# A change to a kernel

A Trainium2 kernel in raw Bass for eight cores. Each change is traced through the code before it is run; then its result is given, and at the end why.

## The inputs

From the reference program:

~~~python
D_MODEL = 1024
BATCH = 8
SEQ = 2048
DEPTH = 1
ATTN_WIDTH = 512
HEAD_DIM = 64
N_DIFF_HEADS = ATTN_WIDTH // (2 * HEAD_DIM)
CONV_WIDTH = 512
CONV_KERNEL = 31
N_BUCKETS = 32
MAX_DISTANCE = 128
Q_BLOCK = 128
LN_EPS = 1e-5
DEEPNORM_ALPHA = (2.0 * DEPTH) ** 0.25
DEEPNORM_BETA = (8.0 * DEPTH) ** -0.25
D_IN = 4 * ATTN_WIDTH + 3 * CONV_WIDTH + 2 * D_MODEL
SPLITS = (ATTN_WIDTH, 2 * ATTN_WIDTH, 3 * ATTN_WIDTH, 4 * ATTN_WIDTH,
          4 * ATTN_WIDTH + 2 * CONV_WIDTH, 4 * ATTN_WIDTH + 3 * CONV_WIDTH)
kernel_name = "hybrid_diffattn_conformer_gated_deepnorm"
def setup_inputs(seed: int = 0) -> dict:
    key = jax.random.key(seed)
    ks = jax.random.split(key, 16)
    f32 = jnp.float32
    x = jax.random.normal(ks[0], (BATCH, SEQ, D_MODEL), f32)
    w_in = jax.random.normal(ks[1], (DEPTH, D_MODEL, D_IN), f32) * D_MODEL ** -0.5
    col_scale = jnp.ones((D_IN,), f32).at[2 * ATTN_WIDTH:3 * ATTN_WIDTH].set(DEEPNORM_BETA)
    w_in = w_in * col_scale
    lambda_qk = jax.random.normal(ks[2], (DEPTH, 4, HEAD_DIM), f32) * 0.1
    subln_w = 1.0 + 0.02 * jax.random.normal(ks[3], (DEPTH, 2 * HEAD_DIM), f32)
    w_attn_proj = jax.random.normal(ks[4], (DEPTH, ATTN_WIDTH, D_MODEL), f32) * ATTN_WIDTH ** -0.5 * DEEPNORM_BETA
    conv_w = jax.random.normal(ks[5], (DEPTH, CONV_KERNEL, CONV_WIDTH), f32) * CONV_KERNEL ** -0.5
    conv_b = 0.02 * jax.random.normal(ks[6], (DEPTH, CONV_WIDTH), f32)
    conv_ln_g = 1.0 + 0.02 * jax.random.normal(ks[7], (DEPTH, CONV_WIDTH), f32)
    conv_ln_b = 0.02 * jax.random.normal(ks[8], (DEPTH, CONV_WIDTH), f32)
    w_conv_proj = jax.random.normal(ks[9], (DEPTH, CONV_WIDTH, D_MODEL), f32) * CONV_WIDTH ** -0.5 * DEEPNORM_BETA
    b_conv_proj = 0.02 * jax.random.normal(ks[10], (DEPTH, D_MODEL), f32)
    w_out = jax.random.normal(ks[11], (DEPTH, D_MODEL, D_MODEL), f32) * D_MODEL ** -0.5 * DEEPNORM_BETA
    post_ln_g = 1.0 + 0.02 * jax.random.normal(ks[12], (DEPTH, D_MODEL), f32)
    post_ln_b = 0.02 * jax.random.normal(ks[13], (DEPTH, D_MODEL), f32)
    rel_bias = 0.5 * jax.random.normal(ks[14], (N_BUCKETS, N_DIFF_HEADS), f32)
    return {"x": x, "w_in": w_in, "lambda_qk": lambda_qk, "subln_w": subln_w,
            "w_attn_proj": w_attn_proj, "conv_w": conv_w, "conv_b": conv_b,
            "conv_ln_g": conv_ln_g, "conv_ln_b": conv_ln_b, "w_conv_proj": w_conv_proj,
            "b_conv_proj": b_conv_proj, "w_out": w_out, "post_ln_g": post_ln_g,
            "post_ln_b": post_ln_b, "rel_bias": rel_bias}
~~~

## The kernel

This version passes the check below. Parts that the changes do not touch are left out, as marked.

~~~python
import math
from contextlib import ExitStack
import numpy as np
import concourse.bass as bass
import concourse.mybir as mybir
from concourse.ap import AP
from concourse.bass_utils import run_bass_kernel_spmd
F32 = mybir.dt.float32
BF16 = mybir.dt.bfloat16
AF = mybir.ActivationFunctionType
ALU = mybir.AluOpType
N_CORES = 8
SEQ = 2048
D_MODEL = 1024
CONV_K = 31
NQ = 8
LN_EPS = 1e-5
LAMBDA_INIT = 0.8 - 0.6 * math.exp(-0.3 * 0)
ALPHA = (2.0 * 1) ** 0.25
# ... lines 20 to 26 stand in the diff
        self.dma = dma
        self.deps = []
# ... lines 29 to 34 stand in the diff
        self.sig_val = 0
        self.prev_ring = None
class Sched:
    ENGS = ("pe", "act", "dve", "pool", "sp")
# ... lines 39 to 44 stand in the diff
        self.q = {e: [] for e in self.ENGS}
        self.last_write = {}
# ... lines 47 to 54 stand in the diff
            if lw is not None:
                deps.append(lw)
            deps.extend(self.readers.get(k, ()))
        for r in reads:
            lw = self.last_write.get(r)
            if lw is not None:
                deps.append(lw)
        for w in writes:
            lw = self.last_write.get(w)
            if lw is not None:
                deps.append(lw)
            deps.extend(self.readers.get(w, ()))
        for b in banks:
            lt = self.bank_last.get(b)
            if lt is not None:
                if lt.eng != eng:
                    deps.append(lt)
                op.order.append(lt)
        seen = set()
        for p in deps:
            if id(p) in seen or p is op:
                continue
            seen.add(id(p))
            op.order.append(p)
            if (not p.dma) and p.eng == eng and eng == "pe":
                continue
            p.signal = True
            op.deps.append(p)
        for r in reads:
            self.readers.setdefault(r, []).append(op)
        for w in writes:
            self.last_write[w] = op
            self.readers[w] = []
        for b in banks:
            self.bank_last[b] = op
        op.us = us if us is not None else self.DMA_US[eng] if dma else self.US[eng]
        op.pos = len(self.q[eng])
        op.fixed = self.fixed
        self.q[eng].append(op)
        return op
    def arrange(self):
        todo = {e: list(self.q[e]) for e in self.ENGS}
        done = {}
        free = {e: 0.0 for e in self.ENGS}
        lane = {"pool": 3.0, "sp": 3.0}
        out = {e: [] for e in self.ENGS}
        ready = {}
        def ready_at(op):
            t = ready.get(id(op))
            if t is None:
                t = 0.0
                for p in op.order:
                    x = done.get(id(p))
                    if x is None:
                        return None
                    if p.eng != op.eng or p.dma:
                        x += 0.13
                    if x > t:
                        t = x
# ... lines 114 to 119 stand in the diff
                cand = []
                for n, op in enumerate(todo[e][:self.AHEAD[e]]):
                    if n > 0 and op.fixed:
                        break
                    t = ready_at(op)
                    if t is not None:
                        cand.append((max(t, free[e]), op))
                choice[e] = None
                if cand:
                    first = min(c[0] for c in cand)
                    cand = [c for c in cand if c[0] <= first + 0.1]
                    choice[e] = cand[0]
            e = min((x for x in self.ENGS if choice[x] is not None), key=lambda x: choice[x][0])
            t, op = choice[e]
# ... lines 134 to 139 stand in the diff
                done[id(op)] = lane[e] + 0.7
            else:
                done[id(op)] = free[e] + (0.16 if e == "pe" else 0.05)
        self.q = out
    def emit(self):
        nc = self.nc
        with ExitStack() as es:
            sems = {}
            for e in ("pe", "act", "dve", "pool", "sp"):
                sems[("c", e)] = es.enter_context(nc.semaphore("c_" + e))
            for e in ("sp", "pool"):
                for i in range(self.RING):
                    sems[("d", e, i)] = es.enter_context(nc.semaphore("d_%s_%d" % (e, i)))
            for e in self.ENGS:
# ... lines 154 to 156 left out
                for op in self.q[e]:
                    if op.dma:
                        slot = nd % self.RING
                        op.sem_key = ("d", e, slot)
                        op.sig_val = 16 * (nd // self.RING + 1)
                        op.prev_ring = ring_last.get(slot)
                        ring_last[slot] = op
                        nd += 1
                    elif op.signal:
                        cnt += 1
                        op.sem_key = ("c", e)
                        op.sig_val = cnt
            block = es.enter_context(nc.Block())
            def run(ename):
                def body(eng):
                    waited = {}
                    for op in self.q[ename]:
                        need = {}
                        for p in op.deps:
                            if need.get(p.sem_key, 0) < p.sig_val:
                                need[p.sem_key] = p.sig_val
                        if op.dma and op.prev_ring is not None:
                            p = op.prev_ring
                            if need.get(p.sem_key, 0) < p.sig_val:
                                need[p.sem_key] = p.sig_val
                        for k, v in need.items():
                            if waited.get(k, 0) < v:
                                eng.wait_ge(sems[k], v)
                                waited[k] = v
                        ins = op.fn(eng)
                        if op.dma:
                            ins.then_inc(sems[op.sem_key], 16)
                        elif op.signal:
                            ins.then_inc(sems[op.sem_key], 1)
# ... lines 191 to 253 left out
def host_prep(inputs, T, D):
    KC = D // 128
# ... lines 256 to 290 left out
def build(T=SEQ, D=D_MODEL):
    KC = D // 128
    NTB = T // 128
    NTT = T // 512
    NH2 = D // 512
    SCALE = 64 ** -0.5
# ... lines 297 to 323 left out
    S = Sched(nc)
    A = Arena(nc, 16512, 229344)
    pdd = [nc.alloc_psum_tensor("pd%d" % i, [128, 1024], F32) for i in range(4)]
    ps = [pdd[k // 2][:, (k % 2) * 512:(k % 2) * 512 + 512] for k in range(8)]
    pd = [pdd[2], pdd[3]]
    psb = [p.bitcast(BF16) for p in ps]
    def B(i):
        return ("ps", i)
    xT = A.alloc("xT", [128, KC, T], BF16)
    oaT = A.alloc("oaT", [128, 4, T], BF16)
    upad = A.alloc("upad", [128, 4, T + 32], BF16)
    ucT = upad
# ... lines 336 to 347 left out
    hg = A.alloc("hg", [128, 4], F32)
    hb = A.alloc("hb", [128, 4], F32)
# ... lines 350 to 361 left out
    UW = 540
    NU4 = 2
    u4 = [A.alloc("u4", [128, 4, UW], BF16) for _ in range(NU4)]
    qT = [A.alloc("qT", [128, T], BF16) for _ in range(2)]
    kT = [A.alloc("kT", [128, T], BF16) for _ in range(2)]
    vaug = A.alloc("vaug", [128, NTB, 4, 130], BF16)
    ycf_off = A.p
    ycf = [A.alloc("ycf", [128, 4, 512], F32), A.alloc_at("ycf", [128, 4, 512], F32, wab_off)]
# ... lines 370 to 373 left out
    var_sb = A.alloc("var_sb", [128, 512], F32)
    rstd_c = A.alloc("rstd_c", [128, 512], F32)
    NTH = 4
    th = [A.alloc("th", [128, 512], F32) for _ in range(NTH)]
    NPT = 4
    pT2 = [A.alloc("pT", [128, 2, 512], BF16) for _ in range(NPT)]
    BT8 = A.alloc("BT8", [128, 4, 2, 128], BF16)
    epi_off = A.p
    NOB = 2
    osb = [A.alloc("osb", [128, 8, 130], F32) for _ in range(NOB)]
    rs = [A.alloc("rs", [128, 8], F32) for _ in range(NOB)]
# ... lines 385 to 389 left out
    NSGA = 4
# ... lines 391 to 404 left out
    def load_wh(h):
        s = h % 2
        S.add("pool", lambda e: e.dma_start(out=wh[s][:, :, :], in_=wh_d[h - 1]),
              writes=[("wh", s)] + [("whc", s, kk) for kk in range(4)], dma=4.9)
    def piece_wh(k):
        S.add("pool", lambda e: e.dma_start(out=wh[0][:, 2 * k:2 * k + 2, :], in_=wh0_d[k]), writes=[("whc", 0, k)], dma=1.25)
    def wh_keys(h):
        return [("wh", h % 2)] + [("whc", h % 2, k) for k in range(4)]
    def load_wab(m):
        S.add("pool", lambda e: e.dma_start(out=wab[m % 2][:, :, :], in_=wab_d[m]), writes=[("wab", m % 2)], dma=3.3)
    def load_xT(t):
        S.add("pool", lambda e: e.dma_start(out=xT[:, :, t * 512:(t + 1) * 512], in_=xt_d[t - 2]), writes=[("xT", t)], dma=6.6)
    def piece_xT(t, k):
        S.add("pool", lambda e: e.dma_start(out=xT[:, 2 * k:2 * k + 2, t * 512:(t + 1) * 512], in_=xt0_d[t][k]),
              writes=[("xTc", t, k)], dma=1.65)
    def xT_keys(t):
        return [("xT", t)] if t > 1 else [("xTc", t, k) for k in range(4)]
# ... lines 422 to 425 left out
    def piece_wv(k):
        S.add("pool", lambda e: e.dma_start(out=wv[:, 2 * k:2 * k + 2, :], in_=wv_d[k]), writes=[("wvc", k)], dma=1.65)
    for k in range(4):
        piece_xT(0, k)
        piece_wv(k)
# ... lines 431 to 442 stand in the diff
             (convw, convw_d, "convw"), (convb, convb_d, "convb"), (clng, clng_d, "clng"), (clnb, clnb_d, "clnb"),
             (bcp, bcp_d, "bcp")]
    for tt, src, key in small:
        if len(tt.shape) == 3:
            S.add("sp", (lambda tt=tt, src=src: lambda e: e.dma_start(out=tt[:, :, :], in_=src[:, :, :]))(), writes=[key], dma=3.0)
        else:
            S.add("sp", (lambda tt=tt, src=src: lambda e: e.dma_start(out=tt[:, :], in_=src))(), writes=[key], dma=3.0)
# ... lines 450 to 458 left out
    for i in range(NU4):
        S.add("dve", us=0.15, fn=lambda e, i=i: e.memset(u4[i][96:128, :, UW - 1:UW], 0.0), writes=[("u4z", i)])
    def setup():
        S.add("dve", us=0.15, fn=lambda e: e.memset(relb[32:33, :], 1.0), writes=["relb1"])
        for h in range(4):
            S.add("dve", us=0.2, fn=(lambda h=h: lambda e: e.tensor_copy(lhsg[h][:, :], relb[:, h:h + 1].to_broadcast([33, 128])))(),
                  reads=["relb", "relb1"], writes=[("lhsg", h)])
        S.add("dve", us=0.17, fn=lambda e: e.tensor_scalar(out=subw8[:, :], in0=subw8[:, :], scalar1=0.5 * (1.0 - LAMBDA_INIT), scalar2=None,
                                               op0=ALU.mult), reads=["subw8"], writes=["subw8"])
        S.add("dve", us=0.17, fn=lambda e: e.tensor_tensor(out=lamp[:, 0:64], in0=lamt[:, 0:64], in1=lamt[:, 64:128], op=ALU.mult),
              reads=["lamt"], writes=["lamp0"])
        S.add("dve", us=0.17, fn=lambda e: e.tensor_tensor(out=lamp[:, 64:128], in0=lamt[:, 128:192], in1=lamt[:, 192:256], op=ALU.mult),
              reads=["lamt"], writes=["lamp1"])
        S.add("dve", us=0.17, fn=lambda e: e.reduce_sum(out=lams[:, 0:1], in_=lamp[:, 0:64], axis=mybir.AxisListType.X),
              reads=["lamp0"], writes=["lams0"])
        S.add("dve", us=0.17, fn=lambda e: e.reduce_sum(out=lams[:, 1:2], in_=lamp[:, 64:128], axis=mybir.AxisListType.X),
              reads=["lamp1"], writes=["lams1"])
        S.add("act", us=0.17, fn=lambda e: e.activation(out=lams[:, 2:4], in_=lams[:, 0:2], func=AF.Exp), reads=["lams0", "lams1"],
              writes=["lams2"])
        S.add("dve", us=0.17, fn=lambda e: e.scalar_tensor_tensor(out=neglam[:, :], in0=lams[:, 3:4], scalar=-LAMBDA_INIT, in1=lams[:, 2:3],
                                                      op0=ALU.add, op1=ALU.subtract), reads=["lams2"], writes=["neglam"])
    def late_tables():
        S.add("dve", us=0.2, fn=lambda e: e.tensor_scalar(out=convw[:, :, :], in0=convw[:, :, :], scalar1=0.5, scalar2=None, op0=ALU.mult),
              reads=["convw"], writes=["convw"])
        S.add("dve", us=4.4, fn=lambda e: e.tensor_tensor(out=w4[:, :, :, :].rearrange("p g q c -> p (g q) c"),
                                               in0=eye32[:, :].unsqueeze(1).to_broadcast([128, 16 * NQ, 32]),
                                               in1=convw[:, :, :].rearrange("p g q -> p (g q)").unsqueeze(2).to_broadcast([128, 16 * NQ, 32]),
                                               op=ALU.mult),
              reads=[("eye32", q) for q in range(4)] + ["convw"], writes=["w4"])
        for dst, src, key, fac in ((hg, clng, "clng", 0.5), (hb, clnb, "clnb", 0.5), (qg, clng, "clng", 0.25), (qb, clnb, "clnb", 0.25)):
            S.add("dve", us=0.17, fn=lambda e, dst=dst, src=src, fac=fac: e.tensor_scalar(out=dst[:, :], in0=src[:, :], scalar1=fac, scalar2=None,
                                                                              op0=ALU.mult), reads=[key], writes=["clnf"])
    def do(f, *a):
        return lambda: f(*a)
# ... lines 493 to 496 left out
    def copy_on(eng, out, in_):
        if eng == "act":
            return lambda e: e.copy(out=out, in_=in_)
        return lambda e: e.tensor_copy(out, in_)
# ... lines 501 to 510 left out
    def qk_unit(which, h, t, bank, eng):
        mm_fm(wh[h % 2], 0 if which == "qT" else 128, t, bank, wh_keys(h))
        sink_qk(qT if which == "qT" else kT, which, h, t, bank, eng)
    pcount = [0]
    def rot_bank():
        pcount[0] += 1
        return 4 + (pcount[0] - 1) % 4
    def v_unit(n):
        bank = rot_bank()
        def mm(e):
            ins = None
            for c in range(KC):
                ins = e.matmul(ps[bank][:, :], xT[:, c, n * 128:(n + 1) * 128], wv[:, c, :], start=(c == 0), stop=(c == KC - 1))
            return ins
        S.add("pe", us=1.73, fn=mm, reads=wv_keys + xT_keys(n // 4), banks=[B(bank)])
        sink_v(n, bank)
    def sink_v(n, bank):
        eng = evac_engine()
# ... lines 529 to 531 left out
    def flush_bt8():
        while bt8_pending:
            bt8_pending.pop(0)()
    def g_step(h):
        gb = 2 + h % 2
        S.add("pe", us=0.95, fn=lambda e: e.matmul(ps[gb][:, 0:384], lhsg[h][:, :], ohs[:, :], start=True, stop=True),
              reads=[("lhsg", h), "ohs"], banks=[B(gb)])
        S.add("dve", us=0.17, fn=lambda e: e.tensor_copy(grep[h % 2][:, 383:384], ps[gb][:, 382:383]), writes=[("gfar", h % 2)], banks=[B(gb)])
        S.add("dve", lambda e: e.tensor_scalar(out=grep[h % 2][:, 0:383], in0=ps[gb][:, 0:383], scalar1=grep[h % 2][:, 383:384], scalar2=None,
                                               op0=ALU.subtract), reads=[("gfar", h % 2)], writes=[("grep", h % 2)], banks=[B(gb)])
        S.add("sp", lambda e: e.dma_start(out=gscr.ap()[h * 128:(h + 1) * 128, :], in_=grep[h % 2][:, :]),
              reads=[("grep", h % 2), ("gfar", h % 2)], writes=[("gscr", h)], dma=5.0)
        for dist in range(2):
            src = AP(gscr, h * 128 * 384 + dist * 128 + 127, [[383, 128], [1, 128]])
            S.add("sp", (lambda src=src, dist=dist: lambda e: e.dma_start(out=btf[2 * h + dist][:, :], in_=src))(), reads=[("gscr", h)],
                  writes=[("btf", 2 * h + dist)], dma=5.0)
            bt8_pending.append((lambda dist=dist: lambda: S.add(
                "dve", lambda e: e.tensor_scalar(out=BT8[:, h, dist, :], in0=btf[2 * h + dist][:, :], scalar1=8.0, scalar2=None, op0=ALU.mult),
                reads=[("btf", 2 * h + dist)], writes=[("BT8", h, dist)]))())
    thc = [0]
    th_busy = set()
    def next_th():
        for k in range(NTH):
            i = (thc[0] + k) % NTH
            if i not in th_busy:
                break
        assert i not in th_busy
        thc[0] = i + 1
# ... lines 560 to 571 stand in the diff
            S.add("dve", lambda e: e.scalar_tensor_tensor(out=sga[s][:, :], in0=th[i][:, :], scalar=1.0, in1=ps[bank][:, :],
                                                          op0=ALU.add, op1=ALU.mult),
                  reads=[("th", i)], writes=[("sga", s)], banks=[B(bank)])
        return i, fin
    def ga_unit(h, t):
        mm_fm(wh[h % 2], 256, t, FB, wh_keys(h))
        later(1, sink_ga(h, t, FB)[1])
    for t in range(2):
        tok = slice(t * 512, (t + 1) * 512)
        acc = [(4 + n, (lambda c, n=n: xT[:, c, t0 + n * 128:t0 + (n + 1) * 128]), (lambda c: wv[:, c, :]), "wvc") for n in range(4)
               for t0 in (t * 512,)]
        acc += [(1 + i, (lambda c, i=i: wh[0][:, c, i * 128:(i + 1) * 128]), (lambda c, tok=tok: xT[:, c, tok]), "whc") for i in range(3)]
        for k in range(4):
            for bank, left_, right, wk in acc:
                def mm0(e, k=k, bank=bank, left_=left_, right=right):
                    ins = None
                    for c in (2 * k, 2 * k + 1):
                        ins = e.matmul(ps[bank][:, :], left_(c), right(c), start=(c == 0), stop=(c == KC - 1))
                    return ins
                S.add("pe", us=0.43, fn=mm0, reads=[("xTc", t, k), ("wvc", k) if wk == "wvc" else ("whc", 0, k)], banks=[B(bank)])
        for n in range(4):
            sink_v(4 * t + n, 4 + n)
# ... lines 594 to 608 stand in the diff
    def later(k, f):
        late.append((cur_step[0] + k, f))
    def run_late(upto):
        while True:
            due = [x for x in late if x[0] <= upto]
            if not due:
                return
            x = min(due, key=lambda y: y[0])
            late.remove(x)
            x[1]()
    bth = {}
    def b_unit(m, t):
        i = next_th()
# ... lines 622 to 628 stand in the diff
        bank = rot_bank()
        mm_fm(wab[m % 2], 128, t, bank, [("wab", m % 2)])
        S.add("dve", lambda e: e.scalar_tensor_tensor(out=upad[:, m, 30 + t * 512:30 + (t + 1) * 512], in0=th[i][:, :], scalar=1.0,
                                                      in1=ps[bank][:, :], op0=ALU.add, op1=ALU.mult),
              reads=[("th", i)], writes=[("u", m, t), ("ut", m, t)], banks=[B(bank)])
    u4c = [0]
    u4slot = {}
    def load_u4(t, cc):
        sl = u4c[0] % NU4
        u4c[0] += 1
        u4slot[(t, cc)] = sl
        for gl in range(4):
            for sh in range(4):
                w = UW if sh < 3 else UW - 1
                S.add("sp", lambda e, gl=gl, sh=sh, w=w: e.dma_start(
                    out=u4[sl][32 * sh:32 * sh + 32, gl, 0:w],
# ... lines 645 to 651 stand in the diff
        def cv(e):
            ins = None
            for q in range(NQ):
                for gl in range(4):
                    ins = e.matmul(ps[FB][32 * gl:32 * gl + 32, :], w4[:, 4 * cc + gl, q, :],
                                   u4[sl][:, gl, 4 * q:4 * q + 512], start=(q == 0), stop=(q == NQ - 1))
            return ins
        S.add("pe", us=1.8, fn=cv, reads=["w4", ("u4z", sl), ("u4all", sl)], banks=[B(FB)])
        yb = ycf[t % 2]
        yk = ("ycf", t % 2, cc)
        def evict():
            S.add("dve", lambda e: e.tensor_scalar(out=yb[:, cc, :], in0=ps[FB][:, :], scalar1=convb[:, cc:cc + 1], scalar2=None, op0=ALU.add),
                  reads=["convb"], writes=[yk], banks=[B(FB)], after=table_keys + ab_keys if t < 2 else [])
        def casts():
            cast_done.add((t, cc))
            S.add("pool", us=0.65, fn=lambda e: e.tensor_copy(ybf[:, cc, :], yb[:, cc, :]), reads=[yk], writes=[("ybf", cc)], after=table_keys if t == 0 else [])
            S.add("act", lambda e: e.activation(out=ysq[:, cc, :], in_=yb[:, cc, :], func=AF.Square),
                  reads=[yk], writes=[("ysq", cc)], after=table_keys if t == 0 else [])
        later(1, evict)
        later(2, casts)
        nxt = conv_order.index((t, cc)) + NU4
        if nxt < len(conv_order):
            load_u4(*conv_order[nxt])
    cast_done = set()
    silu_done = set()
    def mean_unit(t):
        assert all((t, cc) in cast_done for cc in range(4))
        def stats(e):
            ins = None
            for cc in range(4):
                ins = e.matmul(ps[FB][:, :], onesdiv[:, :], ybf[:, cc, :], start=(cc == 0), stop=(cc == 3))
            return ins
        S.add("pe", us=0.87, fn=stats, reads=[("ybf", cc) for cc in range(4)] + ["onesdiv"], banks=[B(FB)])
        S.add("act", lambda e: e.copy(out=mean_sb[:, :], in_=ps[FB][:, :]), writes=["mean_sb"], banks=[B(FB)])
        def mean_sq():
            cast_done.add(("mean", t))
            S.add("dve", lambda e: e.tensor_tensor(out=var_sb[:, :], in0=mean_sb[:, :], in1=mean_sb[:, :], op=ALU.mult),
                  reads=["mean_sb"], writes=["var_sb"])
        later(1, mean_sq)
    def var_unit(t):
        yb = ycf[t % 2]
        def stats(e):
            ins = None
            for cc in range(4):
                ins = e.matmul(ps[FB][:, :], onesdiv[:, :], ysq[:, cc, :], start=(cc == 0), stop=(cc == 3))
            return ins
        S.add("pe", us=0.87, fn=stats, reads=[("ysq", cc) for cc in range(4)] + ["onesdiv"], banks=[B(FB)])
        def variance():
            assert ("mean", t) in cast_done
            S.add("dve", lambda e: e.scalar_tensor_tensor(out=var_sb[:, :], in0=ps[FB][:, :], scalar=LN_EPS, in1=var_sb[:, :],
# ... lines 702 to 708 stand in the diff
            S.add("dve", lambda e: e.tensor_tensor(out=yb[:, cc, :], in0=yb[:, cc, :], in1=mean_sb[:, :], op=ALU.subtract),
                  reads=["mean_sb"], writes=[("ycf", t % 2, cc)])
        def scale(cc):
            S.add("pool", lambda e: e.tensor_tensor(out=yb[:, cc, :], in0=yb[:, cc, :], in1=rstd_c[:, :], op=ALU.mult),
# ... lines 713 to 719 stand in the diff
        def affine(cc):
            S.add("dve", lambda e: e.tensor_scalar(out=yb[:, cc, :], in0=yb[:, cc, :], scalar1=qg[:, cc:cc + 1], scalar2=qb[:, cc:cc + 1],
                                                   op0=ALU.mult, op1=ALU.add), reads=["clnf"], writes=[("ycf", t % 2, cc)])
        def silu(cc, j):
            silu_done.add((t, cc))
# ... lines 725 to 732 stand in the diff
            later(1 + cc, do(centre, cc))
            later(3 + cc, do(scale, cc))
            later(4 + cc, do(act, cc))
    def gc_unit(t, cc, rot=False):
        i = next_th()
# ... lines 738 to 744 stand in the diff
            S.add("dve", lambda e: e.scalar_tensor_tensor(out=th[i][:, :], in0=th[i][:, :], scalar=1.0, in1=ps[bank][:, :],
                                                          op0=ALU.add, op1=ALU.mult),
                  reads=[("th", i)], writes=[("th", i)], banks=[B(bank)])
            S.add("pool", lambda e: e.tensor_tensor(out=u, in0=u, in1=th[i][:, :], op=ALU.mult),
                  reads=[("th", i)], writes=[("ucT", cc, t)])
        if rot:
# ... lines 751 to 757 left out
    def load_wg(m, after=()):
        S.add("pool", lambda e: e.dma_start(out=wg[m][:, :, :], in_=wg_d[m]), writes=[("wg", m)], dma=3.3, after=after)
    def load_wgc():
        S.add("pool", lambda e: e.dma_start(out=wv[:, :, :], in_=wgc_d[:, :, :]), writes=["wgc"], dma=6.6, after=wv_keys)
    def load_wap():
        S.add("pool", lambda e: e.dma_start(out=wap[:, :, :], in_=wap_d), writes=["wap"], dma=6.6,
              after=[("u4all", sl) for sl in range(NU4)] + [("u4z", sl) for sl in range(NU4)])
    def load_wcp():
        S.add("pool", lambda e: e.dma_start(out=wcp[:, :, :], in_=wcp_d), writes=["wcp"], dma=6.6, after=["w4"])
# ... lines 767 to 778 stand in the diff
    def gc_units(t, rot=False):
        return [do(gc_unit, t, cc, rot) for cc in range(4)]
    def ga_units(h):
        return [do(ga_unit, h, t) for t in torder if (h, t) not in sgac]
    def spread(a, b):
        out = []
        na, nb = len(a), len(b)
        i = j = 0
        while i < na or j < nb:
            if j >= nb or (i < na and i * nb <= j * na):
                out.append(a[i])
                i += 1
            else:
                out.append(b[j])
                j += 1
        return out
    def chain(*fs):
# ... lines 796 to 826 stand in the diff
    info = {}
    pending = []
    deferred_tr = []
    ACCB = [0, 1, 2]
    def acc_loc(c, rr):
        a = c * 4 + rr
        return ACCB[a // 3], (a % 3) * 130, (a % 3 == 0)
    def emit_scores(i):
# ... lines 835 to 837 left out
        ncol = 512 - c0
        sb = [4 + (i % 2) * 2, 5 + (i % 2) * 2]
        hs = h % 2
        def sc(e):
            ins = None
            for c in range(2):
                pr = slice(c * 64, (c + 1) * 64)
                ins = e.matmul(ps[sb[c]][:, 0:ncol], kT[hs][pr, j * 128:(j + 1) * 128],
                               qT[hs][pr, t * 512 + c0:(t + 1) * 512], start=True, stop=True)
            for c in range(2):
                for dist in range(2):
# ... lines 849 to 852 left out
                    ins = e.matmul(ps[sb[c]][:, off:off + 128], ident[:, :], BT8[:, h, dist, :], start=False, stop=True,
                                   skip_group_check=True)
            return ins
        n_near = 2 * sum(1 for dist in range(2) if 4 * t <= j + dist < 4 * t + 4)
        near = [("BT8", h, dist) for dist in range(2) if 4 * t <= j + dist < 4 * t + 4]
        S.add("pe", us=0.33 * ncol / 512 + 0.07 * n_near, fn=sc, reads=[("kT", hs, j // 4), ("qT", hs, t), "ident"] + near,
              banks=[B(sb[0]), B(sb[1])])
# ... lines 860 to 866 stand in the diff
        h, t, j = steps[i]
        r, c0, pi = info.pop(i)
        def pv(e, banks=ACCB):
            ins = None
            for c in range(2):
                for rr in range(r, 4):
                    bank, col, first = acc_loc(c, rr)
                    if bank not in banks:
                        continue
                    ins = e.matmul(ps[bank][:, col:col + 130], pT2[pi][:, c, rr * 128 - c0:(rr + 1) * 128 - c0],
                                   vaug[:, j, h, :], start=(j == 0 and first), stop=(j == 4 * t + rr), skip_group_check=True)
            return ins
        for banks in ([[b] for b in ACCB] if j == 0 else [ACCB]):
            S.add("pe", us=0.07 * (8 - 2 * r) / (3 if j == 0 else 1), fn=lambda e, banks=banks: pv(e, banks), reads=[("pT", pi), ("v", j), ("vones", j)], banks=[B(b) for b in banks])
        if j == 4 * t + 3:
            tile_epilogue(h, t)
    def tile_epilogue(h, t):
        ob = tcount[0] % NOB
        tb = tcount[0] % NOAB
        tcount[0] += 1
# ... lines 887 to 898 stand in the diff
        def bc(x):
            return x.unsqueeze(2).to_broadcast([128, 4, 128])
        def c_o1():
            S.add("dve", lambda e: e.tensor_tensor(out=od[ob][:, :, :], in0=osb_[:, 0:4, 0:128], in1=bc(rs[ob][:, 0:4]), op=ALU.mult),
                  reads=[("rs", ob)] + okeys, writes=[("od", ob)])
            S.add("pool", lambda e: e.tensor_tensor(out=osb_[:, 4:8, 0:128], in0=osb_[:, 4:8, 0:128], in1=bc(rs[ob][:, 4:8]), op=ALU.mult),
                  reads=[("rs", ob)] + okeys, writes=[("o2", ob)])
        def c_o2():
            S.add("dve", lambda e: e.tensor_tensor(out=od[ob][:, :, :], in0=od[ob][:, :, :], in1=osb_[:, 4:8, 0:128], op=ALU.add),
                  reads=[("o2", ob)], writes=[("od", ob)])
            S.add("pool", lambda e: e.tensor_tensor(out=osb_[:, 0:4, 0:128], in0=od[ob][:, :, :], in1=od[ob][:, :, :], op=ALU.mult),
                  reads=[("od", ob)], writes=[("o1", ob)])
        def c_ssq():
            S.add("dve", lambda e: e.reduce_sum(out=ssq[ob][:, :], in_=osb_[:, 0:4, 0:128], axis=mybir.AxisListType.X),
                  reads=[("o1", ob)], writes=[("ssq", ob)])
            S.add("dve", us=0.17, fn=lambda e: e.tensor_scalar(out=rstd[ob][:, :], in0=ssq[ob][:, :], scalar1=1.0 / 128.0, scalar2=LN_EPS,
                                                   op0=ALU.mult, op1=ALU.add),
                  reads=[("ssq", ob)], writes=[("rstd", ob)])
            S.add("pool", us=1.0, fn=lambda e: e.tensor_tensor(out=rstd[ob][:, :], in0=rstd[ob][:, :], in1=mhalf[:, 0:4], op=ALU.pow),
                  reads=[("rstd", ob), "mhalf"], writes=[("rstd", ob)])
        def c_f1():
            S.add("dve", lambda e: e.tensor_tensor(out=od[ob][:, :, :], in0=od[ob][:, :, :], in1=bc(rstd[ob][:, 0:4]), op=ALU.mult),
                  reads=[("rstd", ob)], writes=[("od", ob)])
        def c_f2():
            S.add("dve", lambda e: e.tensor_tensor(out=oab[tb][:, :, :], in0=od[ob][:, :, :],
                                                   in1=subw8[:, :].unsqueeze(1).to_broadcast([128, 4, 128]), op=ALU.mult),
                  reads=[("od", ob), "subw8"], writes=[("oab", tb)])
            deferred_tr.append((cur_step[0] + 2, c_tr))
        chunks.extend([c_o1, None, c_o2, None, c_ssq, None, c_f1, c_f2])
        def c_tr():
            def tro(e):
                ins = None
                for rr in range(4):
                    ins = e.transpose(psb[FB][:, rr * 128:(rr + 1) * 128], oab[tb][:, rr, :], ident[:, :])
# ... lines 933 to 939 stand in the diff
    def drain(k):
        while k > 0 and pending:
            ch = pending[0]
            f = ch.pop(0)
            if f is not None:
                f()
            k -= 1
            if not ch:
                pending.pop(0)
# ... lines 949 to 954 left out
    for i in range(len(steps) + LOOK):
        cur_step[0] = i
        if i < len(steps):
            h = steps[i][0]
            if i % per_head == 0:
                for g in range(h):
                    while groups[g]:
                        groups[g].pop(0)()
# ... lines 963 to 1008 left out
        return list(dict.fromkeys(k for a, b, keys in att if a < hi and lo < b for k in keys))
# ... lines 1010 to 1020 left out
    NSL = 6
# ... lines 1022 to 1039 left out
    unit = [0]
# ... lines 1041 to 1050 left out
    def merge_unit(m, ti, lo, hi):
        t = morder[ti]
        bk, sl = next_banks()
# ... lines 1054 to 1067 left out
        S.add("pe", mmC, reads=[("wg", m), "wap", "wcp"] + [("oaT", c, t) for c in range(4)] + [("ucT", c, t) for c in range(4)],
              banks=[B(b) for b in bk], us=5.2 * w / 512)
        for i, sg in ((0, sg1), (1, sg2)):
            S.add("act", lambda e, i=i, sg=sg: e.activation(out=sg[sl][:, 0:w], in_=ps[bk[i]][:, 0:w], func=AF.Sigmoid), writes=[("sg%d" % (i + 1), sl)],
                  banks=[B(bk[i])], after=over("sg%d" % (i + 1), sl) if m < 2 and ti == 0 else [], us=0.15 + 0.45 * w / 512)
# ... lines 1073 to 1078 left out
        S.add("pool", lambda e: e.tensor_tensor(out=mt[:, m, lo:hi], in0=sg1[sl][:, 0:w], in1=sg2[sl][:, 0:w], op=ALU.add),
              reads=[("sg1", sl), ("sg2", sl)], writes=[("mg", m, ti % 2, lo)],
              after=(over("mergedT", ti) if ti < 2 else []) + ([("mg", m, ti % 2, 0)] if lo > 0 else []), us=0.1 + 1.2 * w / 512)
        advance()
    def block_stages(k, b0):
        n = blocks[k]
        sl = k % NSL
        xs = k % NXR
        hk = [("hres", sl)]
        def resid():
            S.add("dve", lambda e: e.scalar_tensor_tensor(out=hres[sl][:, :], in0=xres[xs][:, :], scalar=ALPHA, in1=pdd[b0 // 2][:, :],
                                                          op0=ALU.mult, op1=ALU.add, accum_out=bst[sl][:, 0:1]), us=1.25,
                  reads=[("xres", xs)], writes=hk + [("bst0", sl)], banks=[B(b0), B(b0 + 1)],
                  after=over("hres", sl) + over("bst", sl) + over("nmr", sl) if k < NSL else [])
# ... lines 1093 to 1190 left out
    S.fixed = True
# ... lines 1192 to 1213 left out
~~~

## The check

Each version is built for the chip and then run in the instruction-level simulator with its race detector on. The run must end, and the outputs must be finite and agree with the reference within bounds. A version can fail by a data race, a semaphore race, a deadlock, NaN or inf, wrong values, a read of memory that it has not written, or a refusal by the build. The simulator fills memory that was never written with NaN and refuses most reads of bytes that still belong to an earlier tile. The race detector takes semaphore waits and drains, with what follows from them, as order. Queue order serves between TensorE's matmuls and transposes, except in the row-tile case below; on another engine it does not order a compute instruction's write after an earlier compute instruction's read, whatever the distance. It also counts as data races, when nothing orders them, two engines on one PSUM bank and 32-partition quadrant, reads included; two matmuls from different row tiles of one tiling mode into one bank and quadrant; and two Pool instructions in which different Q7 cores both read or both write the same 16 partitions, the cores being counted from each operand's start partition. A wait on an engine's compute instruction covers its earlier compute instructions. Most reads of SBUF or PSUM bytes last written under another tensor's name are refused, padding included.

## Change 1, to the kernel above

~~~diff
--- before.py
+++ after.py
@@ -20,7 +20,7 @@
 NEG = -30000.0
 _DBG = {}
 class _Op:
-    __slots__ = ("eng", "fn", "deps", "order", "us", "pos", "fixed", "dma", "signal", "sem_key", "sig_val", "prev_ring")
+    __slots__ = ("eng", "fn", "deps", "order", "us", "pos", "fixed", "tab", "dma", "signal", "sem_key", "sig_val", "prev_ring")
     def __init__(self, eng, fn, dma):
         self.eng = eng
         self.fn = fn
@@ -29,6 +29,7 @@
         self.order = []
         self.us = 0.0
         self.fixed = False
+        self.tab = None
         self.pos = 0
         self.signal = False
         self.sem_key = None
@@ -39,6 +40,7 @@
     RING = 24
     US = {"pe": 1.73, "act": 0.6, "dve": 0.69, "pool": 1.3, "sp": 0.1}
     DMA_US = {"pool": 0.75, "sp": 0.55}
+    TABLE_US = 1.28
     AHEAD = {"pe": 14, "act": 10, "dve": 16, "pool": 10, "sp": 1}
     def __init__(self, nc):
         self.nc = nc
@@ -47,8 +49,9 @@
         self.readers = {}
         self.bank_last = {}
         self.fixed = False
-    def add(self, eng, fn, reads=(), writes=(), banks=(), dma=False, after=(), us=None):
+    def add(self, eng, fn, reads=(), writes=(), banks=(), dma=False, after=(), us=None, tab=None):
         op = _Op(eng, fn, dma)
+        op.tab = tab
         deps = []
         for k in after:
             lw = self.last_write.get(k)
@@ -114,6 +117,7 @@
                 ready[id(op)] = t
             return t
         choice = {e: None for e in self.ENGS}
+        table = None
         stale = set(self.ENGS)
         while any(todo.values()):
             for e in self.ENGS:
@@ -134,6 +138,10 @@
             todo[e].remove(op)
             out[e].append(op)
             free[e] = t + op.us
+            if op.tab is not None:
+                if op.tab != table:
+                    free[e] += self.TABLE_US
+                table = op.tab
             if op.dma:
                 start = max(free[e] + 1.3, lane[e])
                 lane[e] = start + op.dma
@@ -431,12 +439,13 @@
         piece_wh(k)
     for k in range(4):
         piece_xT(1, k)
+    load_wab(0)
     load_xT(2)
-    load_wab(0)
     load_xT(3)
     load_wab(1)
+    load_wh(1)
     wv_keys = [("wvc", k) for k in range(4)]
-    S.add("sp", lambda e: e.nop(), reads=[("whc", 0, 3)])
+    S.add("sp", lambda e: e.nop(), reads=[("xT", 2)])
     S.add("sp", lambda e: e.dma_start(out=relb[0:32, :], in_=relb_d[:, :]), writes=["relb"], dma=3.0)
     S.add("sp", lambda e: e.dma_start(out=ohs[:, :], in_=oh_d[:, :]), writes=["ohs"], dma=3.0)
     small = [(subw8, subln_d.partition_broadcast(128), "subw8"), (lamt, lam_d.partition_broadcast(128), "lamt"),
@@ -560,12 +569,13 @@
         th_busy.add(i)
         return i
     sgac = {}
+    sga_free = list(range(NSGA))
     sga_done = set()
     def sink_ga(h, t, bank):
-        s = len(sgac) % NSGA
+        s = sga_free.pop(0)
         sgac[(h, t)] = s
         i = next_th()
-        S.add("act", lambda e: e.activation(out=th[i][:, :], in_=ps[bank][:, :], func=AF.Tanh, scale=0.5), writes=[("th", i)], banks=[B(bank)])
+        S.add("act", lambda e: e.activation(out=th[i][:, :], in_=ps[bank][:, :], func=AF.Tanh, scale=0.5), tab="tanh", writes=[("th", i)], banks=[B(bank)])
         def fin():
             sga_done.add((h, t))
             th_busy.discard(i)
@@ -594,15 +604,6 @@
         sink_qk(qT, "qT", 0, t, 1, "dve")
         sink_qk(kT, "kT", 0, t, 2, "act")
         sink_ga(0, t, 3)[1]()
-        if t == 1:
-            setup()
-    for t in range(2, NTT):
-        qk_unit("qT", 0, t, rot_bank(), "dve")
-        qk_unit("kT", 0, t, rot_bank(), "act")
-        for n in range(4 * t, 4 * t + 4):
-            v_unit(n)
-        g_step(2 * t - 4)
-        g_step(2 * t - 3)
     FB = 3
     cur_step = [0]
     late = []
@@ -622,7 +623,7 @@
         bth[(m, t)] = i
         bank = rot_bank()
         mm_fm(wab[m % 2], 0, t, bank, [("wab", m % 2)])
-        S.add("act", lambda e: e.activation(out=th[i][:, :], in_=ps[bank][:, :], func=AF.Tanh, scale=0.5), writes=[("th", i)], banks=[B(bank)])
+        S.add("act", lambda e: e.activation(out=th[i][:, :], in_=ps[bank][:, :], func=AF.Tanh, scale=0.5), tab="tanh", writes=[("th", i)], banks=[B(bank)])
     def a_unit(m, t):
         i = bth[(m, t)]
         th_busy.discard(i)
@@ -645,7 +646,8 @@
                     in_=upad[32 * gl:32 * gl + 32, cc, t * 512 + sh:t * 512 + sh + w]),
                     reads=["upad0", ("u", cc, t)] + ([("ut", cc, t - 1)] if t > 0 else []),
                     writes=[("u4", sl, gl, sh)], dma=0.5, after=[("u4all", sl)])
-        S.add("sp", lambda e: e.nop(), reads=[("u4", sl, gl, sh) for gl in range(4) for sh in range(4)], writes=[("u4all", sl)])
+        S.add("sp", lambda e: e.nop(), reads=[("u4", sl, gl, sh) for gl in range(4) for sh in range(4)],
+              writes=[("u4all", sl), ("u4done", t, cc)])
     conv_order = [(t, cc) for t in range(NTT) for cc in range(4)]
     def conv_unit(t, cc):
         sl = u4slot[(t, cc)]
@@ -702,7 +704,7 @@
                                                           op0=ALU.add, op1=ALU.subtract),
                   reads=["var_sb"], writes=["var_sb"], banks=[B(FB)])
         def root():
-            S.add("act", us=1.85, fn=lambda e: e.activation(out=var_sb[:, :], in_=var_sb[:, :], func=AF.Ln), reads=["var_sb"], writes=["var_sb"])
+            S.add("act", us=0.63, tab="ln", fn=lambda e: e.activation(out=var_sb[:, :], in_=var_sb[:, :], func=AF.Ln), reads=["var_sb"], writes=["var_sb"])
             S.add("act", us=0.6, fn=lambda e: e.activation(out=rstd_c[:, :], in_=var_sb[:, :], func=AF.Exp, scale=-0.5),
                   reads=["var_sb"], writes=["rstd_c"])
         def centre(cc):
@@ -713,7 +715,7 @@
                   reads=["rstd_c"], writes=[("ycf", t % 2, cc)])
         def act(cc):
             j = next_th()
-            S.add("act", us=0.75, fn=lambda e: e.activation(out=th[j][:, :], in_=yb[:, cc, :], func=AF.Tanh, scale=hg[:, cc:cc + 1], bias=hb[:, cc:cc + 1]),
+            S.add("act", us=0.82, tab="tanh", fn=lambda e: e.activation(out=th[j][:, :], in_=yb[:, cc, :], func=AF.Tanh, scale=hg[:, cc:cc + 1], bias=hb[:, cc:cc + 1]),
                   reads=[("ycf", t % 2, cc), "clnf"], writes=[("th", j)])
             later(1, lambda: affine(cc))
             later(2, lambda: silu(cc, j))
@@ -725,8 +727,7 @@
             th_busy.discard(j)
             S.add("dve", lambda e: e.scalar_tensor_tensor(out=ucT[:, cc, t * 512:(t + 1) * 512], in0=th[j][:, :], scalar=1.0, in1=yb[:, cc, :],
                                                           op0=ALU.add, op1=ALU.mult),
-                  reads=[("th", j), ("ycf", t % 2, cc)], writes=[("ucT", cc, t)],
-                  after=[("u", cc, t)] + ([("ut", cc, t - 1)] if t > 0 else []))
+                  reads=[("th", j), ("ycf", t % 2, cc), ("u4done", t, cc)], writes=[("ucT", cc, t)])
         later(1, variance)
         later(2, root)
         for cc in range(4):
@@ -738,7 +739,7 @@
         u = ucT[:, cc, t * 512:(t + 1) * 512]
         bank = rot_bank() if rot else FB
         mm_fm(wv, cc * 128, t, bank, ["wgc"])
-        S.add("act", lambda e: e.activation(out=th[i][:, :], in_=ps[bank][:, :], func=AF.Tanh, scale=0.5), writes=[("th", i)], banks=[B(bank)])
+        S.add("act", lambda e: e.activation(out=th[i][:, :], in_=ps[bank][:, :], func=AF.Tanh, scale=0.5), tab="tanh", writes=[("th", i)], banks=[B(bank)])
         def fin():
             assert (t, cc) in silu_done
             th_busy.discard(i)
@@ -767,12 +768,14 @@
     torder = (3, 0, 2, 1)
     morder = (0, 2, 3, 1)
     LOOK = 2
-    def qk_units(h):
-        out = [do(qk_unit, "qT", h, torder[0], FB, "dve")]
+    def qk_units(h, rot=False):
+        def unit(which, t, eng):
+            qk_unit(which, h, t, rot_bank() if rot else FB, eng)
+        out = [do(unit, "qT", torder[0], "dve")]
         for t in range(NTT):
-            out.append(do(qk_unit, "kT", h, t, FB, "act"))
+            out.append(do(unit, "kT", t, "act"))
         for t in torder[1:]:
-            out.append(do(qk_unit, "qT", h, t, FB, "dve"))
+            out.append(do(unit, "qT", t, "dve"))
         return out
     def conv_units(t):
         return [do(conv_unit, t, cc) for cc in range(4)] + [do(mean_unit, t), do(var_unit, t)]
@@ -796,31 +799,48 @@
         return lambda: [f() for f in fs]
     def tail_of(units, f):
         return units[:-1] + [chain(units[-1], f)]
-    for m in range(4):
+    def glu(m, t):
+        b_unit(m, t)
+        a_unit(m, t)
+    for t in range(2):
+        glu(0, t)
+    for t in range(2, NTT):
+        qk_unit("qT", 0, t, rot_bank(), "dve")
+        qk_unit("kT", 0, t, rot_bank(), "act")
+        for n in range(4 * t, 4 * t + 4):
+            v_unit(n)
+        glu(0, t)
+    load_wab(2)
+    load_wgc()
+    load_u4(0, 0)
+    for t in range(NTT):
+        glu(1, t)
+        g_step(t)
+    load_wab(3)
+    load_u4(0, 1)
+    setup()
+    for i, u in enumerate(qk_units(1, True)):
+        u()
+        if i == 3:
+            late_tables()
+    for m in range(2, 4):
         for t in range(NTT):
-            b_unit(m, t)
-            a_unit(m, t)
-            if m == 0 and t == 1:
-                flush_bt8()
-            if m == 1 and t == 0:
-                load_wab(2)
-            if m == 2 and t == 0:
-                load_wab(3)
-                load_wgc()
-                load_wh(1)
-        if m == 0:
-            late_tables()
-        if m < NU4:
-            load_u4(0, m)
+            glu(m, t)
+        if m == 2:
+            flush_bt8()
     wh_all = [("wh", 0), ("wh", 1)]
+    convs = [conv_units(t) for t in range(NTT)]
+    g0 = tail_of(ga_units(0), do(load_wh, 2))
+    h1 = spread(tail_of(ga_units(1), do(load_wh, 3)), qk_units(2))
+    g3, c3 = ga_units(3), convs[2][2:] + convs[3]
     groups = [
-        spread(conv_units(0), spread(tail_of(ga_units(0), do(load_wh, 2)), qk_units(1))),
-        spread(conv_units(1), spread(tail_of(ga_units(1), do(load_wh, 3)), qk_units(2))),
-        spread(conv_units(2), spread(ga_units(2), qk_units(3))),
-        spread(tail_of(conv_units(3), chain(load_wcp, load_wap)), spread(ga_units(3), gc_units(0))) +
-        tail_of(gc_units(1), chain(*[do(load_wg, m, wh_all) for m in range(3)])),
+        g0[:1] + convs[0][:4] + g0[1:] + convs[0][4:] + convs[1][:4],
+        h1[:2] + convs[1][4:5] + h1[2:4] + convs[1][5:] + h1[4:],
+        spread(convs[2][:2], spread(ga_units(2), qk_units(3))),
+        g3[:1] + c3[:2] + g3[1:2] + c3[2:4] + g3[2:3] + c3[4:8] + tail_of(g3[3:], chain(*[do(load_wg, m, wh_all) for m in range(3)])) +
+        tail_of(c3[8:], chain(load_wcp, load_wap)),
     ]
-    rest = gc_units(2, True) + gc_units(3, True)
+    rest = [u for t in morder for u in gc_units(t, True)]
     steps = [(h, t, j) for h in range(4) for t in torder for j in range(4 * t + 4)]
     ptc = [0]
     tcount = [0]
@@ -860,7 +880,7 @@
         pi = ptc[0] % NPT
         ptc[0] += 1
         pdv = pd[i % 2][:, :].rearrange("p (c n) -> p c n", c=2)
-        S.add("act", us=0.12 + 2 * ncol / 1200, fn=lambda e: e.activation(out=pT2[pi][:, :, 0:ncol], in_=pdv[:, :, 0:ncol], func=AF.Exp, scale=SCALE),
+        S.add("act", us=0.2 + 2 * ncol / 1230, fn=lambda e: e.activation(out=pT2[pi][:, :, 0:ncol], in_=pdv[:, :, 0:ncol], func=AF.Exp, scale=SCALE),
               writes=[("pT", pi)], banks=[B(sb[0]), B(sb[1])])
         info[i] = (r, c0, pi)
     def emit_pv(i):
@@ -887,12 +907,12 @@
         osb_ = osb[ob]
         for bi, bank in enumerate(ACCB):
             na = 3 if bi < 2 else 2
-            S.add("act", us=0.43, fn=copy_on("act", osb_[:, 3 * bi:3 * bi + na, :], ps[bank][:, 0:na * 130].rearrange("p (a e) -> p a e", a=na)),
+            S.add("act", us=0.5, fn=copy_on("act", osb_[:, 3 * bi:3 * bi + na, :], ps[bank][:, 0:na * 130].rearrange("p (a e) -> p a e", a=na)),
                   writes=[("o", ob, bi)], banks=[B(bank)], after=[("o1", ob), ("o2", ob)])
         okeys = [("o", ob, bi) for bi in range(3)]
         chunks = [None]
         def c_rs():
-            S.add("dve", us=0.17, fn=lambda e: e.reciprocal(out=rs[ob][:, 0:8], in_=osb_[:, :, 128]), reads=okeys, writes=[("rs", ob)])
+            S.add("dve", us=0.2, fn=lambda e: e.reciprocal(out=rs[ob][:, 0:8], in_=osb_[:, :, 128]), reads=okeys, writes=[("rs", ob)])
             S.add("dve", us=0.17, fn=lambda e: e.tensor_scalar(out=rs[ob][:, 4:8], in0=rs[ob][:, 4:8], scalar1=neglam[:, 0:1], scalar2=None,
                                                    op0=ALU.mult), reads=[("rs", ob), "neglam"], writes=[("rs", ob)])
         chunks.append(c_rs)
@@ -933,7 +953,8 @@
                 return ins
             S.add("pe", us=0.26, fn=tro, reads=[("oab", tb), "ident"], banks=[B(FB)])
             s = sgac[(h, t)]
-            assert (h, t) in sga_done and all(sgac[x] != s or x == (h, t) for x in list(sgac)[list(sgac).index((h, t)):])
+            assert (h, t) in sga_done
+            sga_free.append(s)
             S.add("dve", lambda e: e.tensor_tensor(out=oaT[:, h, t * 512:(t + 1) * 512], in0=psb[FB][:, 0:512], in1=sga[s][:, :], op=ALU.mult),
                   reads=[("sga", s)], writes=[("oaT", h, t)], banks=[B(FB)])
         pending.append(chunks)
~~~

### Trace

1. Hunks in order.
- `_Op`, `add`, `arrange`: a `tab` field and a `TABLE_US` cost, affecting only the modelled times.
- Prologue loads: `load_wab(0)` moves before `load_xT(2)`, `load_wh(1)` moves up, and the SP nop now reads `("xT", 2)`.
- `sink_ga`: slot comes from the free list `sga_free`, returned in `c_tr`.
- The prologue loses the `setup()` call, the t = 2, 3 units and the `g_step` calls.
- `load_u4`: the closing nop also writes `("u4done", t, cc)`; `silu` reads that key and drops its `after`.
- `tab=` and `us=` values on activations.
- `qk_units(h, rot)`: optional banks 4 to 7.
- New main order: `glu`, qk/v units, loads, `g_step`, `setup()`, `qk_units(1, True)` with `late_tables` after its fourth unit, `glu` for m = 2, `flush_bt8`, `glu` for m = 3.
- `groups` and `rest` are rebuilt.
- The assertion in `c_tr` is shortened.

2. `tab`. In `arrange` it only adds to `free[e]`. `ready_at` still returns None while any member of `op.order` is not done, so dependencies hold whatever the times are. Closed.

3. Prologue loads. The SP nop depends on the last write of `("xT", 2)`, and `load_xT(2)` is added before the nop. No Pool DMA printed there waits on SP, so no cycle forms. `load_wh(1)` writes slot 1, which no unit reads before `qk_units(1, True)`; that reader uses `wh_keys(1)` and so finds this write. Whether `wh[1]` shares bytes with something else stands in left-out lines.

4. `silu` against the u4 reads. Does dropping `after=[("u", cc, t)]` let `ucT = upad` be overwritten while a DMA still reads it? `ucT` at t covers columns 512t to 512t+511. `load_u4(t, cc)` reads 512t to 512t+541, and `load_u4(t-1, cc)` reads up to 512t+29. For t = 1 these are 512 to 1053 and 0 to 541 against a write of 512 to 1023. The nop reads all sixteen `("u4", sl, gl, sh)` keys, so SP waits for each DMA's full 16, then signals under `u4done`. SP has `AHEAD` 1, so the nop of t-1 and its waits came before. Those DMAs had themselves waited for the DVE writers of `u` and `ut`. `silu`'s `reads=[..., ("u4done", t, cc)]` closes this.

5. `sga_free`. It begins as [0, 1, 2, 3]. The prologue takes 0 and 1 for (0,0) and (0,1); `g0` takes 2 and 3 for (0,3) and (0,2). Head 1 needs slots during group 1. Head 0 runs tiles 3, 0, 2, 1 with 16, 4, 12 and 8 steps, so three tiles end by step 32 of 40 and their `c_tr` returns slots two steps after the epilogue chunks. A reused slot is rewritten with `writes=[("sga", s)]`, which waits for the earlier reader in `c_tr`. The exact pacing of group pops is left out, but the printed counts leave room.

6. Weight reloads. `load_wab(2)` comes after all `glu(0, t)` and `load_wab(3)` after all `glu(1, t)`, so the readers of `("wab", 0)` and `("wab", 1)` are registered first. `load_wgc()` overwrites `wv` with `after=wv_keys`; the v units for n = 8 to 15 are added before it. All three loads are ordered.

7. `load_u4` calls. `load_u4(0, 0)` follows `glu(0, 0..3)` and `load_u4(0, 1)` follows `glu(1, 0..3)`; `u4c` gives slots 0 and 1. `conv_unit(0, 0)` then loads (0, 2), after `glu(2, t)`. Writers precede readers.

8. The moved `setup()`. It contains the only printed writes of `lhsg`: `S.add("dve", ... e.tensor_copy(lhsg[h][:, :], relb[:, h:h + 1].to_broadcast([33, 128]))`, `writes=[("lhsg", h)]`. `g_step` reads it: `e.matmul(ps[gb][:, 0:384], lhsg[h][:, :], ohs[:, :], ...)`, `reads=[("lhsg", h), "ohs"]`. Before the change, `setup()` was called at t == 1, and `g_step(2 * t - 4)` only from t = 2, so the write came first. Now the order is:
`for t in range(NTT): glu(1, t); g_step(t)`, then `load_wab(3)`, `load_u4(0, 1)`, `setup()`.
Can `g_step(0)` still wait for the copy?

9. By hand, at `g_step(0)`: `self.last_write.get(("lhsg", 0))` is None, as no earlier op has that key. The matmul gets no dependency for `lhsg`, only for `ohs` and bank 2. `readers[("lhsg", 0)]` receives the matmul. The same holds for h = 1, 2, 3. Later `setup()` adds the copy; its `writes` pass extends `deps` with `self.readers.get(w)`, which is that matmul. The copy therefore waits for the matmul, the reverse of what the data needs. `arrange` cannot swap them, since `ready_at` of the copy needs the matmul done.

10. Could `lhsg` have been filled elsewhere? A second `setup()` in the unchanged left-out lines would have scaled `subw8` twice in the passing version, so that is excluded in practice. The printed code has no other write of `lhsg`. All 33 partitions of `lhsg[0]` are thus unwritten at the first `g_step(0)` matmul. The copy's later wait orders the pair, so this is not a race.

11. Consequence if the read went on: the bytes hold NaN, so `ps[2]` fills with NaN, `grep` takes it, `gscr` and `btf` carry it, and `BT8` adds it to the scores. The root event is the read itself.

12. The rest. `qk_units(1, True)` writes `qT[1]` and `kT[1]` through banks 4 to 7; `flush_bt8` follows all `g_step` calls. `late_tables` precedes the convolutions that read `w4`. In group 3 `c3` has 4 + 6 units, and `load_wcp` comes after the last convolution, with `after=["w4"]`. `gc_units(0)` and `gc_units(1)` move to `rest`, after the var units. No earlier fault appears.

13. Weighing. One fault is certain on every schedule: the four `g_step` matmuls read `lhsg` before `setup()` writes it, and the scheduler pins the copy behind them. It is met in the prologue, well before any output. The forecast is a read of never-written SBUF at the `g_step(0)` matmul; the alternative form of the same fault is a report of the NaN it carries.

Verdict before the run: it reads memory that it has not written, or goes out of bounds (chance of passing: 3 in 100).

### Result

The version read memory that it had not written, or went out of bounds.

~~~text
RuntimeError: Attempt to read data for sbuf tensor lhsg_78_120 (id: 83) accessed memory that's uninitialized
~~~

## Trying a fix

Steps 8 to 10 found this fault: the tensor `lhsg` in the message is what `g_step(0)` reads before `setup()` is added. The call must precede the `g_step` loop; just ahead of it, it still follows the delayed `relb` load. No other printed table has the slip.

~~~diff
--- before.py
+++ after.py
@@ -814,4 +814,5 @@
     load_wgc()
     load_u4(0, 0)
+    setup()
     for t in range(NTT):
         glu(1, t)
@@ -819,5 +820,4 @@
     load_wab(3)
     load_u4(0, 1)
-    setup()
     for i, u in enumerate(qk_units(1, True)):
         u()
~~~

Each `g_step` matmul now finds the copy as last writer of `("lhsg", h)` and waits for it. The copies wait for `relb` and `relb1`, added earlier, so no cycle forms. `setup()` still runs once, and no allocation or count changes. The risk is a fault that the early stop hid, such as bytes shared with the earlier `load_wh(1)` or the rebuilt late groups, whose layouts are partly left out. A pass is likely. Chance of passing: 87 in 100.

The patched version passed the check.

The run confirms that, with `setup()` added before the `g_step` loop, nothing else in change 1 fails the check; the patched version was not run on a chip. The patch cures the fault: each `lhsg` copy is now registered ahead of its reader. It gives up only the late place of `setup()`. Calling `g_step` after `setup()` in a loop of its own, still before `flush_bt8()`, would by the same rule also mend it, though it was not run. The risks that the forecast raised over left-out lines did not show.

## Why change 1 failed

`add` derives order from the sequence of calls: a reader waits only for a write added before it, and a write added later is made to wait for that reader. In the kernel before the change, the call of `setup()` at `t == 1` preceded the first `g_step`, at t = 2. The change adds the four `g_step` calls first and `setup()` after their loop, so their matmuls get no wait for the `lhsg` copies and read bytes that nothing has written.

The fault would reach a chip too, although the change was not run on one: the matmul would multiply whatever bytes SBUF held, which through `grep`, `gscr`, `btf` and `BT8` enter the scores. That follows from the code.

The trace in hindsight. The forecast before the first run was right. Steps 8 and 9 decided it, and they hold. Recounts hold: the columns 512 to 1053 and 0 to 541, the 16, 4, 12 and 8 steps making 32 of 40, and the 4 + 6 units of `c3`. Step 5 rested on pop pacing that is left out ("the printed counts leave room"), step 3 on the unseen placement of `wh`, and step 10 on an inference about left-out lines. The failing run bears out step 10. Since that run reached the simulator, the whole kernel had been built: no `sga_free.pop(0)` met an empty list and no assertion fired, so the pacing of step 5 held. The patched version keeps the early `load_wh(1)`, the `u4done` key and the rebuilt groups, and it passed, so none of them held a second fault that the check finds. The run tested them together, not one by one.

To carry over. When a change moves a setup call in a kernel whose scheduler builds waits from the order of `add` calls, list each key the moved block writes and check that every reader that needs the new value is added after that write; a reader added earlier gets no wait for it, and the writer is made to wait for it.
